# A change to a kernel

A Trainium2 kernel in raw Bass. Each change is traced through the code before it is run; then its result is given, and at the end why.

## The inputs

From the reference program:

~~~python
D_MODEL = 1024
BATCH = 1
SEQ = 1024
DEPTH = 1
HEAD_DIM = 64
N_SB_HEADS = 8
N_FOX_HEADS = 8
D_SB = N_SB_HEADS * HEAD_DIM
D_FOX = N_FOX_HEADS * HEAD_DIM
D_MIX = D_SB + D_FOX
D_IN = 3 * D_SB + 3 * D_FOX + D_MIX + N_FOX_HEADS
Q_BLOCK = 128
EPS = 1e-6
kernel_name = "hybrid_stickbreaking_fox_adaln"
_drawn_inputs = setup_inputs
def setup_inputs(seed: int = 0) -> dict:
    key = jax.random.key(seed)
    ks = jax.random.split(key, 12)
    x = jax.random.normal(ks[0], (BATCH, SEQ, D_MODEL), jnp.float32)
    c = jax.random.normal(ks[1], (BATCH, D_MODEL), jnp.float32)
    w_ada = jax.random.normal(ks[2], (DEPTH, D_MODEL, 3 * D_MODEL), jnp.float32) * (0.1 * D_MODEL ** -0.5)
    b_ada = jax.random.normal(ks[3], (DEPTH, 3 * D_MODEL), jnp.float32) * 0.02
    g_norm = 1.0 + 0.02 * jax.random.normal(ks[4], (DEPTH, D_MODEL), jnp.float32)
    w_in = jax.random.normal(ks[5], (DEPTH, D_MODEL, D_IN), jnp.float32) * (D_MODEL ** -0.5)
    b_f = (jnp.linspace(1.0, 6.0, N_FOX_HEADS, dtype=jnp.float32)[None, :]
           + 0.1 * jax.random.normal(ks[6], (DEPTH, N_FOX_HEADS), jnp.float32))
    g_grp = 1.0 + 0.02 * jax.random.normal(ks[7], (DEPTH, D_MIX), jnp.float32)
    w_out = jax.random.normal(ks[8], (DEPTH, D_MIX, D_MODEL), jnp.float32) * (D_MIX ** -0.5)
    g_final = 1.0 + 0.02 * jax.random.normal(ks[9], (D_MODEL,), jnp.float32)
    return {"x": x, "c": c, "w_ada": w_ada, "b_ada": b_ada, "g_norm": g_norm,
            "w_in": w_in, "b_f": b_f, "g_grp": g_grp, "w_out": w_out, "g_final": g_final}
def setup_inputs(seed=0):
    import zlib
    import numpy as np
    out = dict(_drawn_inputs(seed))
    spreads = {}
    factors = {'g_norm': 3.303, 'g_grp': 5.587, 'g_final': 2.848}
    for name, (base, spread) in spreads.items():
        noise = np.random.default_rng([zlib.crc32(name.encode()), seed]).standard_normal(out[name].shape)
        drawn = base * np.exp(spread * noise) if base else spread * noise
        out[name] = __import__('jax').numpy.asarray(drawn.astype(out[name].dtype))
    for name, factor in factors.items():
        out[name] = (out[name] * factor).astype(out[name].dtype)
    return out
~~~

## The kernel

This version passes the check below. Parts that the changes do not touch are left out, as marked.

~~~python
from contextlib import ExitStack
import numpy as np
import concourse.bass as bass
from concourse import mybir
def hybrid_trunk_kernel(nc, x, c, w_ada_t, b_ada_cols, g_norm_cols, w_in, b_f_col, g_grp_cols, w_out, g_final,
                        identity, out):
    fp32 = mybir.dt.float32
    fp32r = mybir.dt.float32r
    bf16 = mybir.dt.bfloat16
    ALU = mybir.AluOpType
    ACT = mybir.ActivationFunctionType
    P = 128
    SEQ, D = x.shape
    HD = 64
    DC = D // P
    TB = SEQ // P
    HALF = 512
    NHALF = SEQ // HALF
    N_TYPE = 512
    PAIRS = 2 * N_TYPE // P
    STEPS = 2 * TB
    UNITS = PAIRS * STEPS
    GROUPS = UNITS // 2
    EPS = 1e-6
    MASKED = -1e30
    SCALE = HD ** -0.5
    LOWEST = -3e38
    def is_sb(g):
        return (g // STEPS) % 2 == 0
    def unit(g):
        return g // STEPS, (g % STEPS) // TB, g % TB
    def pieces(g):
        n = (g % TB + 1) * P
        return [(a, min(a + HALF, n)) for a in range(0, n, HALF)]
    def tgroups(g):
        n = g % TB + 1
        return [(a, min(a + 4, n)) for a in range(0, n, 4)]
    def numbered(events):
        return {e: i + 1 for i, e in enumerate(events)}
    blocks = [(0, "q"), (0, "k"), (0, "v"), (-1, "f")]
    for p in range(PAIRS):
        if p + 1 < PAIRS:
            blocks += [(p + 1, "q"), (p + 1, "k"), (p, "g"), (p + 1, "v")]
        else:
            blocks += [(p, "g")]
    N_FIRST = 4
    units = [(0, "q", 0), (0, "k", 0), (0, "q", 1), (0, "k", 1)]
    units += [(p, kind, h) for p, kind in blocks[2:] for h in range(NHALF)]
    block_no = {b: i for i, b in enumerate(blocks)}
    unit_no = {u: i for i, u in enumerate(units)}
    def w_columns(p, kind):
        t, j = p % 2, p // 2
        if kind == "f":
            return w_in[:, 8 * N_TYPE:8 * N_TYPE + 8], 8
        base = 6 * N_TYPE + t * N_TYPE if kind == "g" else (3 * t + "qkv".index(kind)) * N_TYPE
        return w_in[:, base + P * j:base + P * (j + 1)], P
    all_units = list(range(UNITS))
    S_PIECE = numbered([(g, j) for g in all_units for j in range(len(pieces(g)))])
    SB_PIECE = numbered([(g, j) for g in all_units if is_sb(g) for j in range(len(pieces(g)))])
    FX_PIECE = numbered([(g, j) for g in all_units if not is_sb(g) for j in range(len(pieces(g)))])
    SB_UNIT = numbered([g for g in all_units if is_sb(g)])
    FX_UNIT = numbered([g for g in all_units if not is_sb(g)])
    piece_list = list(S_PIECE)
    def squares_step(p):
        return 3 if p == PAIRS - 1 else 4
    t_items = []
    for g in all_units + [UNITS]:
        p, i = g // STEPS, g % STEPS
        if g < UNITS and i == 0:
            t_items += [("V", p, 0), ("V", p, 1)]
        if g == UNITS or p >= 1 and i == squares_step(p):
            t_items.append(("SS", p - 1, 0))
        if g < UNITS:
            t_items += [("T", g, j) for j in range(len(tgroups(g)))]
    T_ITEM = numbered(t_items)
    T_HI = numbered([e for e in t_items if e[0] != "SS"])
    LO_UNITS = numbered([u for u in units if u[1] != "v"])
    LAST = PAIRS - 1
    Y_SPLIT = numbered([LAST - 1, LAST])
    jobs = [("w", h, m) for h in range(NHALF) for m in range(DC)]
    jobs += [("y", h, m) for m in range(LAST - 2) for h in range(NHALF)]
    job_steps = [(p, i) for p in (1, 3) for i in (1, 2, 4, 5, 7, 8, 10, 11)]
    job_steps += [(LAST - 2, i) for i in (1, 2, 3, 5, 6, 7, 9, 10, 11, 12)]
    JOB_AT = dict(zip(job_steps, range(len(jobs))))
    JOBS_BY = {p: sum(q <= p for q, _ in job_steps) for p in range(-1, PAIRS)}
    QUARTERS = 4
    QUARTER_AT = {(LAST - 1, 3 + 3 * k): k for k in range(QUARTERS)}
    STORED = 3
    sb_tiles = [(t + TB - STORED) % TB for t in range(TB)]
    sb_units = [(sb_tiles[t], h) for t, h in ((0, 0), (1, 0), (0, 1), (1, 1))]
    sb_units += [(t, h) for t in sb_tiles[2:] for h in range(2)]
    SB_FROM = 4
    SB_AT = {i: range((i - SB_FROM) * len(sb_units) // (STEPS - SB_FROM),
                      (i - SB_FROM + 1) * len(sb_units) // (STEPS - SB_FROM)) for i in range(SB_FROM, STEPS)}
    SB_NO = numbered(sb_units)
    X_AT = {1: (0, 1, 2), 3: (3,), 6: (4,)}
    x_tiles = x.rearrange("(t p) d -> t p d", p=P)
    out_tiles = out.rearrange("(t p) d -> t p d", p=P)
    ada_tiles = w_ada_t.rearrange("(n p) k -> n p k", p=P)
    wo_tiles = w_out.rearrange("(m p) n -> m p n", p=P)
    ctx = ExitStack()
    with ctx:
        def sb(name, shape, dt=fp32):
            return ctx.enter_context(nc.sbuf_tensor(name, shape, dt))
        def sem(name):
            return ctx.enter_context(nc.semaphore(name))
        y_dram = nc.dram_tensor("y_scratch", (PAIRS, P, SEQ), fp32, kind="Internal").ap()
        y_split_dram = nc.dram_tensor("y_split_scratch", (PAIRS, P, 2, SEQ), fp32, kind="Internal").ap()
        w_split_dram = nc.dram_tensor("w_split_scratch", (NHALF, 2, P, DC, HALF), fp32, kind="Internal").ap()
        c_dram = nc.dram_tensor("forget_scratch", (8, SEQ), fp32, kind="Internal").ap()
        sb_dram = nc.dram_tensor("sb_out_scratch", (TB, P, D), fp32, kind="Internal").ap()
        gate_dram = nc.dram_tensor("gate_scratch", (1, D), fp32, kind="Internal").ap()
# ... lines 113 to 117 left out
        stacks = sb("stacks", [P, 2, 2, 3, SEQ], fp32r)
# ... lines 119 to 122 left out
        U = [work[:, 0, :], work[:, 1, :]]
        R = [work[:, 2, :], work[:, 3, :]]
        CUM = [work[:, 4, :], work[:, 5, :]]
        VT = work[:, 6, :]
        O_T = work[:, 7, :]
        G_T = work[:, 8, :]
# ... lines 129 to 153 left out
        psum = ctx.enter_context(nc.psum_tensor("psum", [P, 8, 512], fp32))
        PROJ = [psum[:, 0, :], psum[:, 1, :]]
        SCORE = [psum[:, 2, :], psum[:, 3, :], psum[:, 4, :]]
        TRANS = [psum[:, 5, :], psum[:, 6, :]]
        OUT = psum[:, 7, :]
# ... lines 159 to 161 left out
        s_c = sem("s_c")
        s_csig = sem("s_csig")
        s_cact = sem("s_cact")
        s_ada = sem("s_ada")
        s_acol = sem("s_acol")
        s_ssx = sem("s_ssx")
        s_rv = sem("s_rv")
        s_rs = sem("s_rs")
        s_rn = sem("s_rn")
        s_xn = sem("s_xn")
        s_xt = sem("s_xt")
        s_hhi = sem("s_hhi")
        s_hf = sem("s_hf")
        s_hlo = sem("s_hlo")
        s_mask = sem("s_mask")
        s_maskb = sem("s_maskb")
        s_ones = sem("s_ones")
        s_wraw = sem("s_wraw")
        s_whi = sem("s_whi")
        s_wlo = sem("s_wlo")
        s_proj = sem("s_proj")
        s_phi = sem("s_phi")
        s_plo = sem("s_plo")
        s_f = sem("s_f")
        s_fa = sem("s_fa")
        s_cum = sem("s_cum")
        s_cumb = sem("s_cumb")
        s_score = sem("s_score")
        s_sig = sem("s_sig")
        s_scan = sem("s_scan")
        s_logit = sem("s_logit")
        s_max = sem("s_max")
        s_exp = sem("s_exp")
        s_inv = sem("s_inv")
        s_prob = sem("s_prob")
        s_t = sem("s_t")
        s_thi = sem("s_thi")
        s_tfree = sem("s_tfree")
        s_pv = sem("s_pv")
        s_pvs = sem("s_pvs")
        s_pvd = sem("s_pvd")
        s_y = sem("s_y")
        s_sq = sem("s_sq")
# ... lines 205 to 235 left out
        XBANK = [0, 1, 2, 3, 4, 5, 6, 7]
        def x_piece_bank(n):
            return XBANK[n] if n < 8 else XBANK[2 + (n - 8) % 6]
        def w_slot(b):
            return b % 2
        def y_parts(m):
            kind, j = m % 2, m // 2
            if kind == 0 and j < 3:
                flat = stacks[:, 0, :, :, :].rearrange("p h s n -> p (h s) n")
                return flat[:, 2 * j + 1, :], flat[:, 2 * j, :]
            if kind == 0:
                flat = v_stack[:, 0, :, :, :].rearrange("p h b n -> p h (b n)")
                return flat[:, 0, :], flat[:, 1, :]
            if j < 2:
                return tuple(w[:, j].rearrange("p c n -> p (c n)") for w in (w_hi, w_lo))
            return stacks[:, 1, j - 2, 1, :], stacks[:, 1, j - 2, 0, :]
        w_flat = w_raw[:].rearrange("p c n -> p (c n)")
        GATE_LAST = w_flat
        Z = [G_T, R[0], R[1], VT, CUM[0], G_T, R[0], R[1]]
        RES = Z[STORED:] + [U[1], O_T, U[0]]
        SQUARES = U[0]
        def gate_of(p):
            return GATE_LAST if p == LAST else G_T
        WA_SLOT = [6, 7, 8, 5]
        @block.sync
        def _(sp):
# ... lines 262 to 264 left out
            def load_w(b):
                p, kind = blocks[b]
                src, n = w_columns(p, kind)
                if b >= 1:
                    sp.wait_ge(s_wlo, b)
                sp.dma_start(w_raw[:, :, 0:n], src.rearrange("(c p) n -> p c n", p=P)).then_inc(s_wraw, 16)
            for n in range(2 * DC):
                if n == 3:
# ... lines 273 to 282 left out
            def load_gate(n):
                sp.dma_start(work[:, n % 4, :], ada_tiles[2 * DC + n]).then_inc(s_wg[n % 4], 16)
# ... lines 285 to 293 left out
            sp.dma_start(gate_dram.rearrange("a (b p) -> p (a b)", p=P), a_cols,
                         allow_slow_non_contiguous=True).then_inc(s_gst, 16)
            sp.wait_ge(s_f, 4)
            sp.dma_start(c_dram, CUM[0][0:8, :]).then_inc(s_cum, 16)
            def load_job(n):
# ... lines 299 to 313 left out
                src = wo_tiles[m] if kind == "w" else y_dram[m]
                sp.dma_start(R[slot][:, 0:HALF], src[:, cols]).then_inc(s_jld[slot], 16)
            def store_job(n):
                kind, half, m = jobs[n]
                slot = n % 2
                sp.wait_ge(s_jlo, n + 1)
                dst = (w_split_dram[half, :, :, m, :].rearrange("s p n -> p s n") if kind == "w"
                       else y_split_dram[m, :, :, half * HALF:(half + 1) * HALF])
                sp.dma_start(dst, R[slot].rearrange("p (s n) -> p s n", s=2)).then_inc(s_jst[slot], 16)
# ... lines 323 to 336 left out
            def load_x_again(n):
                if n == 0:
                    sp.wait_ge(s_ylo, Y_SPLIT[LAST - 1])
                    for slot in range(2):
                        sp.wait_ge(s_jst[slot], 16 * len(range(slot, len(jobs), 2)))
                    sp.wait_ge(s_prob, LAST * STEPS)
                if n == 3:
# ... lines 344 to 349 left out
            def store_z(n):
                sp.wait_ge(s_osb, SB_NO[sb_tiles[n], 1])
                sp.dma_start(sb_dram[n], Z[n]).then_inc(s_zst[n], 16)
# ... lines 353 to 388 left out
            def load_z(n):
                sp.wait_ge(s_zst[n], 16)
                sp.dma_start(RES[sb_tiles[n]], sb_dram[n]).then_inc(s_zld[n], 16)
# ... lines 392 to 403 left out
        def _(pool):
# ... lines 405 to 410 left out
            def split_w(b):
                if b >= 2:
                    pool.wait_ge(s_proj, unit_no[blocks[b - 2] + (1,)] + 1)
                pool.wait_ge(s_wraw, 16 * (b + 1))
                nc.gpsimd.tensor_scalar(w_hi[:, w_slot(b)], w_raw[:], 1.0, 1.0, ALU.mult, ALU.mult).then_inc(s_whi, 1)
                pool.wait_ge(s_whi, b + 1)
                nc.gpsimd.tensor_tensor(w_lo[:, w_slot(b)], w_raw[:], w_hi[:, w_slot(b)].bitcast(fp32),
                                        ALU.subtract).then_inc(s_wlo, 1)
            def do_job(n):
                kind, half, m = jobs[n]
                slot = n % 2
                piece, hi = R[slot][:, 0:HALF], R[slot][:, HALF:2 * HALF]
                pool.wait_ge(s_jld[slot], 16 * (n // 2 + 1))
                if kind == "w":
                    pool.wait_ge(s_grow, 16 * (half + 1))
                    nc.gpsimd.tensor_tensor(piece, piece, gate_half[:], ALU.mult).then_inc(s_jsc, 1)
                    pool.wait_ge(s_jsc, n + 1)
                nc.gpsimd.tensor_scalar(hi.bitcast(fp32r), piece, 1.0, 1.0, ALU.mult, ALU.mult).then_inc(s_jhi, 1)
                pool.wait_ge(s_jhi, n + 1)
                nc.gpsimd.tensor_tensor(piece.bitcast(fp32r), piece, hi, ALU.subtract).then_inc(s_jlo, 1)
            def split_quarter(k):
                width = SEQ // QUARTERS
                piece, hi = gate_half[:, 0:width], gate_half[:, width:2 * width]
                pool.wait_ge(s_qld, 16 * (k + 1))
                nc.gpsimd.tensor_scalar(hi.bitcast(fp32r), piece, 1.0, 1.0, ALU.mult, ALU.mult).then_inc(s_qhi, 1)
                pool.wait_ge(s_qhi, k + 1)
                nc.gpsimd.tensor_tensor(piece.bitcast(fp32r), piece, hi, ALU.subtract).then_inc(s_qlo, 1)
            def load_y_parts(m):
                if m == LAST - 2:
# ... lines 440 to 450 left out
                else:
                    pool.dma_start(stacks[:, 1, 0, 0:2, :], y_split_dram[m]).then_inc(s_ypl[m], 16)
            def load_wo(kind, half):
                rows = slice(kind * DC // 2, (kind + 1) * DC // 2)
                cols = slice(half * HALF, (half + 1) * HALF)
                pool.dma_start(h_lo[:, rows, cols], w_split_dram[half, 0, :, rows, :]).then_inc(s_wol[2 * kind + half], 16)
                pool.dma_start(h_hi[:, rows, cols], w_split_dram[half, 1, :, rows, :]).then_inc(s_wol[2 * kind + half], 16)
            split_w(0)
            split_w(1)
            for n in range(2 * DC):
# ... lines 461 to 463 left out
                nc.gpsimd.tensor_tensor(h_lo[:, d, cols], CUM[1][:, (n % 2) * HALF:(n % 2 + 1) * HALF],
                                        h_hi[:, d, cols].bitcast(fp32), ALU.subtract).then_inc(s_hlo, 1)
            split_w(2)
            split_w(3)
            def sb_probs(g):
                n = (g % TB + 1) * P
                pool.wait_ge(s_scan, SB_UNIT[g])
                nc.gpsimd.tensor_tensor(U[g % 2][:, 0:n - 1], U[g % 2][:, 0:n - 1], R[g % 2][:, 1:n],
                                        ALU.mult).then_inc(s_prob, 1)
            def fx_probs(g):
                n = (g % TB + 1) * P
                pool.wait_ge(s_inv, FX_UNIT[g])
                nc.gpsimd.tensor_scalar(U[g % 2][:, 0:n], U[g % 2][:, 0:n], row_inv[:, g % 2:g % 2 + 1], 1.0,
                                        ALU.mult, ALU.mult).then_inc(s_prob, 1)
            def gate_pair(p):
                pool.wait_ge(s_pvd, (p + 1) * STEPS // 2)
                pool.wait_ge(s_plo, LO_UNITS[p, "g", 1])
                nc.gpsimd.tensor_tensor(G_T, G_T, O_T, ALU.mult).then_inc(s_y, 1)
            def square_pair(p):
                pool.wait_ge(s_t, T_ITEM["V", p + 1, 1])
                nc.gpsimd.tensor_tensor(VT, O_T, O_T, ALU.mult).then_inc(s_sq, 1)
# ... lines 485 to 487 left out
            for g in range(UNITS):
# ... lines 489 to 511 left out
                if p == LAST:
                    if i == 2:
                        pool.wait_ge(s_proj, unit_no[p, "g", 0] + 1)
                        load_wo(0, 0)
                    if i == 4:
                        pool.wait_ge(s_proj, unit_no[p, "g", 1] + 1)
                        load_wo(0, 1)
                    if i == 6:
# ... lines 520 to 533 left out
        def _(act):
# ... lines 535 to 537 left out
            act.dma_start(g_grp_sb, g_grp_cols).then_inc(s_const, 16)
            act.dma_start(b_f_sb, b_f_col).then_inc(s_const, 16)
            act.wait_ge(s_c, 16)
            nc.scalar.activation(CUM[1], CUM[0], ACT.Sigmoid).then_inc(s_csig, 1)
            def x_squares(h):
                for t in range(4 * h, 4 * h + 4):
                    act.wait_ge(s_x[t % 4], 16 * (h + 1))
                    nc.scalar.activation(h_lo[:, t % 4 + 4, :] if h == 0 else pt_hi[:, 4 * (t % 2):4 * (t % 2) + 4, :],
                                         work[:, t % 4, :] if h == 0
                                         else work[:, t % 4, :].rearrange("p (a n) -> p a n", a=4), ACT.Square,
                                         accum_out=ss_x[:, t:t + 1]).then_inc(s_ssx, 1)
                    if h == 1 and t < 6:
                        act.wait_ge(s_ssx, t + 1)
                act.wait_ge(s_rv, h + 1)
                nc.scalar.activation(rms_s[:, 4 * h:4 * h + 4], rms_v[:, 4 * h:4 * h + 4], ACT.Sqrt).then_inc(s_rs, 1)
            def h_piece(n):
                th, d = n // DC, n % DC
                act.wait_ge(s_xt, n + 1)
                nc.scalar.activation(h_hi[:, d, th * HALF:(th + 1) * HALF], psum[:, x_piece_bank(n), :],
                                     ACT.Identity, scale=a_cols[:, d:d + 1],
                                     bias=ada[:, d:d + 1]).then_inc(s_hhi, 1)
            def proj_out(u):
                p, kind, th = units[u]
                bank = PROJ[u % 2]
                st = p % 2
                cols = slice(th * HALF, (th + 1) * HALF)
                act.wait_ge(s_proj, u + 1)
                if kind == "q":
                    nc.scalar.activation(stacks[0:HD, st, 0, 0, cols], bank[0:HD, :], ACT.Copy, scale=SCALE)
                    nc.scalar.activation(stacks[0:HD, st, 1, 0, cols], bank[HD:P, :], ACT.Copy,
                                         scale=SCALE).then_inc(s_phi, 1)
                elif kind == "k":
                    for a in range(2):
                        src = bank[a * HD:(a + 1) * HD, :]
                        nc.scalar.activation(stacks[0:HD, st, a, 1, cols], src, ACT.Copy)
                        last = nc.scalar.activation(stacks[HD:P, st, a, 1, cols], src, ACT.Copy)
                    last.then_inc(s_phi, 1)
                elif kind == "v":
                    if p >= 2:
                        act.wait_ge(s_tfree, T_ITEM["SS", p - 2, 0])
                    nc.scalar.activation(VT[:, cols], bank, ACT.Copy).then_inc(s_phi, 1)
                elif kind == "g":
                    if p == LAST:
                        act.wait_ge(s_wlo, len(blocks))
                    elif p >= 1:
                        act.wait_ge(s_yst, 16 * p)
                    nc.scalar.activation(gate_of(p)[:, cols], bank, ACT.Sigmoid).then_inc(s_phi, 1)
                else:
                    nc.scalar.activation(CUM[1][0:8, cols], bank[0:8, :], ACT.Abs, bias=b_f_sb).then_inc(s_phi, 1)
            def scores_out(g):
                for j, (a, e) in enumerate(pieces(g)):
                    if is_sb(g):
                        if j == 0 and g % STEPS < 2 and JOBS_BY[g // STEPS - 1] > 0:
                            n = JOBS_BY[g // STEPS - 1]
                            act.wait_ge(s_jst[g % 2], 16 * len(range(g % 2, n, 2)))
                        if j == 0 and g >= 2:
                            act.wait_ge(s_t, T_ITEM["T", g - 2, len(tgroups(g - 2)) - 1])
                        act.wait_ge(s_score, S_PIECE[g, j])
                        bank = SCORE[(S_PIECE[g, j] - 1) % 3][:, 0:e - a]
                        nc.scalar.activation(U[g % 2][:, a:e], bank, ACT.Sigmoid)
                        nc.scalar.activation(R[g % 2][:, a:e], bank, ACT.Sigmoid, scale=-1.0).then_inc(s_sig, 1)
                if not is_sb(g):
                    n = (g % TB + 1) * P
                    act.wait_ge(s_max, FX_UNIT[g])
                    nc.scalar.activation(U[g % 2][:, 0:n], U[g % 2][:, 0:n], ACT.Exp, bias=neg_max[:, g % 2:g % 2 + 1],
                                         accum_out=row_sum[:, g % 2:g % 2 + 1]).then_inc(s_exp, 1)
            def values_out(q):
                a = (q // (TB // 2)) % 2
                act.wait_ge(s_pv, q + 1)
                if q >= 2:
                    act.wait_ge(s_pvd, q - 1)
                nc.scalar.activation(o_shift[a * HD:(a + 1) * HD, q % 2, :], OUT[HD:P, 0:2 * P],
                                     ACT.Copy).then_inc(s_pvs, 1)
            def vt_out(p):
                for j in range(2):
                    n = T_ITEM["V", p, j]
                    act.wait_ge(s_t, n)
                    bank = TRANS[(n - 1) % 2].rearrange("p (b d) -> p b d", d=P)
                    for a in range(2):
                        last = nc.scalar.activation(v_stack[:, p % 2, a, 4 * j:4 * j + 4, 0:HD],
                                                    bank[:, :, a * HD:(a + 1) * HD], ACT.Copy)
                    last.then_inc(s_thi, 1)
            def pt_out(g):
                for j, (a, e) in enumerate(tgroups(g)):
                    n = T_ITEM["T", g, j]
                    act.wait_ge(s_t, n)
                    if j == 0 and g % 2 == 0 and g >= 2:
                        act.wait_ge(s_pv, g // 2)
                    bank = TRANS[(n - 1) % 2][:, 0:(e - a) * P].rearrange("p (b q) -> p b q", q=P)
                    nc.scalar.activation(pt_hi[:, a:e, (g % 2) * P:(g % 2 + 1) * P], bank,
                                         ACT.Copy).then_inc(s_thi, 1)
            def store(t):
                act.wait_ge(s_done, t + 1)
                act.dma_start(out_tiles[t], RES[t]).then_inc(s_store[t], 16)
            def final_square(t):
                act.wait_ge(s_fin, t + 1)
                nc.scalar.activation(pt_hi[:].rearrange("p a n -> p (a n)")[:, (t % 2) * D:(t % 2 + 1) * D], RES[t],
                                     ACT.Square, accum_out=ss_x[:, t:t + 1]).then_inc(s_fsq, 1)
                act.wait_ge(s_rv, 5 + t)
                nc.scalar.activation(row_sum[:, t % 2:t % 2 + 1], row_max[:, t % 2:t % 2 + 1],
                                     ACT.Sqrt).then_inc(s_rs, 1)
# ... lines 639 to 642 left out
            x_squares(1)
            proj_out(0)
            for n in range(DC, DC + 6):
                h_piece(n)
            proj_out(1)
            for n in range(DC + 6, 2 * DC):
                h_piece(n)
            for u in range(2, 2 * N_FIRST):
                proj_out(u)
            act.wait_ge(s_phi, 2 * N_FIRST)
            nc.scalar.activation(CUM[1][0:8, :], CUM[1][0:8, :], ACT.Exp, scale=-1.0).then_inc(s_fa, 1)
            act.wait_ge(s_fa, 1)
            nc.scalar.activation(CUM[1][0:8, :], CUM[1][0:8, :], ACT.Ln, bias=1.0).then_inc(s_fa, 1)
            act.wait_ge(s_ada, 3 * DC)
            scores_out(0)
            scores_out(1)
            for g in range(UNITS):
                p, i = g // STEPS, g % STEPS
                u = 2 * N_FIRST + 8 * p + i // 2
                if p == LAST and i == squares_step(p) + 1:
                    act.wait_ge(s_rv, 3)
                    nc.scalar.activation(rms_s[:, 0:TB], rms_v[:, 0:TB], ACT.Sqrt).then_inc(s_rs, 1)
                if g % 2 == 0 and g >= 2:
                    values_out(g // 2 - 1)
                if i == 0:
                    vt_out(p)
                pt_out(g)
                if g + 2 < UNITS:
                    scores_out(g + 2)
                if i % 2 == 1 and u < len(units):
                    proj_out(u)
            values_out(GROUPS - 1)
            act.wait_ge(s_rv, 4)
            nc.scalar.activation(rms_s[:, TB:2 * TB], rms_v[:, TB:2 * TB], ACT.Sqrt).then_inc(s_rs, 1)
            act.wait_ge(s_pv, GROUPS)
            for t in range(TB):
                final_square(t)
                if t >= 1:
                    store(t - 1)
            store(TB - 1)
        @block.vector
        def _(dve):
            refined = [0]
            def inverse_root(y, v, s, t, number):
                steps = refined[0]
                dve.wait_ge(s_rs, number)
                nc.vector.reciprocal(y, s).then_inc(s_rn, 1)
                dve.wait_ge(s_rn, steps + 1)
                nc.vector.tensor_tensor(t, y, y, ALU.mult).then_inc(s_rn, 1)
                dve.wait_ge(s_rn, steps + 2)
                nc.vector.tensor_tensor(t, t, v, ALU.mult).then_inc(s_rn, 1)
                dve.wait_ge(s_rn, steps + 3)
# ... lines 695 to 699 left out
            def mean_square(v, ss, n):
                nc.vector.tensor_scalar(v, ss, 1.0 / n, EPS, ALU.mult, ALU.add).then_inc(s_rv, 1)
            def normalise_x(h):
                dve.wait_ge(s_ssx, 4 * h + 4)
                mean_square(rms_v[:, 4 * h:4 * h + 4], ss_x[:, 4 * h:4 * h + 4], D)
                dve.wait_ge(s_rv, h + 1)
                inverse_root(rms_y[:, 4 * h:4 * h + 4], rms_v[:, 4 * h:4 * h + 4], rms_s[:, 4 * h:4 * h + 4],
                             rms_t[:, 4 * h:4 * h + 4], h + 1)
                for t in range(4):
                    nc.vector.tensor_scalar(work[:, t, :], work[:, t, :], rms_y[:, 4 * h + t:4 * h + t + 1], None,
                                            ALU.mult).then_inc(s_xn, 1)
# ... lines 711 to 715 left out
            def ada_column(n, stage, loaded, loads):
                dve.wait_ge(loaded, 16 * loads)
                junk = h_lo[:, n % 4, :] if n < 2 * DC else pt_lo[:, 4 * (n % 2):4 * (n % 2) + 4, :]
                if n >= 2 * DC:
                    stage = stage.rearrange("p (a n) -> p a n", a=4)
                c_act = CUM[0] if n < 2 * DC else CUM[0].rearrange("p (a n) -> p a n", a=4)
                if n >= 2:
                    dve.wait_ge(s_ada, n - 1)
                nc.vector.tensor_tensor_reduce(out=junk, in0=stage, in1=c_act, scale=1.0, scalar=0.0,
                                               op0=ALU.mult, op1=ALU.add,
                                               accum_out=ada[:, n:n + 1]).then_inc(s_ada, 1)
            for n in range(2 * DC):
                if n == 4:
                    normalise_x(0)
                ada_column(n, work[:, WA_SLOT[n % 4], :], s_wa[n % 4], n // 4 + 1)
            dve.wait_ge(s_const, 16 * 4)
            dve.wait_ge(s_ada, 2 * DC)
            nc.vector.tensor_tensor(ada[:, 0:2 * DC], ada[:, 0:2 * DC], b_ada_sb[:, 0:2 * DC],
                                    ALU.add).then_inc(s_acol, 1)
            dve.wait_ge(s_acol, 1)
            nc.vector.tensor_scalar(a_cols[:], ada[:, DC:2 * DC], 1.0, None, ALU.add).then_inc(s_acol, 1)
            dve.wait_ge(s_acol, 2)
            nc.vector.tensor_tensor(a_cols[:], a_cols[:], g_norm_sb, ALU.mult).then_inc(s_acol, 1)
            dve.wait_ge(s_acol, 3)
            def h_piece(n):
                dve.wait_ge(s_hhi, n + 1)
                if n >= 2:
                    dve.wait_ge(s_hlo, n - 1)
                d = n % DC
                nc.vector.tensor_scalar(CUM[1][:, (n % 2) * HALF:(n % 2 + 1) * HALF], psum[:, x_piece_bank(n), :],
                                        a_cols[:, d:d + 1], ada[:, d:d + 1], ALU.mult, ALU.add).then_inc(s_hf, 1)
            def proj_out(u):
                p, kind, th = units[u]
                bank = PROJ[u % 2]
                st = p % 2
                cols = slice(th * HALF, (th + 1) * HALF)
                if kind == "v":
                    return
                dve.wait_ge(s_phi, u + 1)
                if kind == "q":
                    for a in range(2):
                        last = nc.vector.scalar_tensor_tensor(
                            out=stacks[HD:P, st, a, 0, cols], in0=bank[a * HD:(a + 1) * HD, :], scalar=SCALE,
                            in1=stacks[0:HD, st, a, 0, cols].bitcast(fp32), op0=ALU.mult, op1=ALU.subtract)
                    last.then_inc(s_plo, 1)
                elif kind == "k":
                    for a in range(2):
                        for half in range(2):
                            last = nc.vector.tensor_tensor(
                                stacks[half * HD:(half + 1) * HD, st, a, 2, cols], bank[a * HD:(a + 1) * HD, :],
                                stacks[0:HD, st, a, 1, cols].bitcast(fp32), ALU.subtract)
                    last.then_inc(s_plo, 1)
                elif kind == "g":
                    gate = gate_of(p)[:, cols]
                    nc.vector.scalar_tensor_tensor(out=gate, in0=bank, scalar=g_grp_sb[:, p_col(p):p_col(p) + 1],
                                                   in1=gate, op0=ALU.mult, op1=ALU.mult).then_inc(s_plo, 1)
                else:
                    if th == 0:
                        nc.vector.tensor_scalar(bf_neg, b_f_sb, -1.0, None, ALU.mult).then_inc(s_f, 1)
                        dve.wait_ge(s_f, 1)
                    nc.vector.tensor_scalar(G_T[0:8, cols], bank[0:8, :], -1.0, bf_neg, ALU.mult,
                                            ALU.add).then_inc(s_plo, 1)
            def p_col(p):
                return (p % 2) * (PAIRS // 2) + p // 2
            def scores_out(g):
                n = (g % TB + 1) * P
                if is_sb(g):
                    dve.wait_ge(s_sig, SB_PIECE[g, len(pieces(g)) - 1])
                    nc.vector.tensor_tensor_scan(R[g % 2][:, 0:n][:, ::-1], R[g % 2][:, 0:n][:, ::-1],
                                                 R[g % 2][:, 0:n][:, ::-1], 1.0, ALU.mult,
                                                 ALU.bypass).then_inc(s_scan, 1)
                    return
                k = FX_UNIT[g]
                slot = g % 2
                if g % TB == 0:
                    dve.wait_ge(s_cumb, 32 * (g // (2 * STEPS) + 1))
                dve.wait_ge(s_t, T_ITEM["T", g - 2, len(tgroups(g - 2)) - 1])
                if k > 2:
                    dve.wait_ge(s_max, k - 2)
                for j, (a, e) in enumerate(pieces(g)):
                    dve.wait_ge(s_score, S_PIECE[g, j])
                    nc.vector.tensor_tensor_reduce(
                        out=U[slot][:, a:e], in0=SCORE[(S_PIECE[g, j] - 1) % 3][:, 0:e - a],
                        in1=CUM[unit(g)[1]][:, a:e], scale=1.0, scalar=LOWEST, op0=ALU.add, op1=ALU.max,
                        accum_out=row_max[:, 2 * slot + j:2 * slot + j + 1]).then_inc(s_logit, 1)
                dve.wait_ge(s_logit, FX_PIECE[g, len(pieces(g)) - 1])
                nc.vector.tensor_reduce(neg_max[:, slot:slot + 1], row_max[:, 2 * slot:2 * slot + len(pieces(g))],
                                        op=ALU.max, axis=mybir.AxisListType.X, negate=True).then_inc(s_max, 1)
            def inverse_sum(g):
                dve.wait_ge(s_exp, FX_UNIT[g])
                nc.vector.reciprocal(row_inv[:, g % 2:g % 2 + 1], row_sum[:, g % 2:g % 2 + 1]).then_inc(s_inv, 1)
            def values_out(q):
                a = (q // (TB // 2)) % 2
                qb = (2 * q) % TB
                dve.wait_ge(s_pvs, q + 1)
                if q % (STEPS // 2) == 0 and q > 0:
                    dve.wait_ge(s_sq, q // (STEPS // 2))
                nc.vector.tensor_tensor(O_T[a * HD:(a + 1) * HD, qb * P:(qb + 2) * P], OUT[0:HD, 0:2 * P],
                                        o_shift[a * HD:(a + 1) * HD, q % 2, :], ALU.add).then_inc(s_pvd, 1)
            def vt_out(p):
                for j in range(2):
                    n = T_ITEM["V", p, j]
                    dve.wait_ge(s_thi, T_HI["V", p, j])
                    bank = TRANS[(n - 1) % 2].rearrange("p (b d) -> p b d", d=P)
                    for a in range(2):
                        last = nc.vector.tensor_tensor(v_stack[:, p % 2, a, 4 * j:4 * j + 4, HD:P],
                                                       bank[:, :, a * HD:(a + 1) * HD],
                                                       v_stack[:, p % 2, a, 4 * j:4 * j + 4, 0:HD].bitcast(fp32),
                                                       ALU.subtract)
                    last.then_inc(s_tfree, 1)
            def squares_out(p):
                n = T_ITEM["SS", p, 0]
                dve.wait_ge(s_t, n)
                if p >= 2:
                    dve.wait_ge(s_tfree, T_ITEM["SS", p - 2, 0])
                cols = slice((p % 2) * TB, (p % 2 + 1) * TB)
                nc.vector.tensor_tensor(ss_o[:, cols], TRANS[(n - 1) % 2][:, 0:TB], ss_o[:, cols],
                                        ALU.add).then_inc(s_tfree, 1)
            def pt_out(g):
                for j, (a, e) in enumerate(tgroups(g)):
                    n = T_ITEM["T", g, j]
                    dve.wait_ge(s_thi, T_HI["T", g, j])
                    bank = TRANS[(n - 1) % 2][:, 0:(e - a) * P].rearrange("p (b q) -> p b q", q=P)
                    q0 = (g % 2) * P
                    nc.vector.tensor_tensor(pt_lo[:, a:e, q0:q0 + P], bank, pt_hi[:, a:e, q0:q0 + P].bitcast(fp32),
                                            ALU.subtract).then_inc(s_tfree, 1)
            def sb_part_out(n):
                t, h = sb_units[n]
                k = sb_tiles.index(t)
                half = Z[k][:, h * HALF:(h + 1) * HALF]
                dve.wait_ge(s_opb, n + 1)
                dve.wait_ge(s_xr[k], 16)
                nc.vector.scalar_tensor_tensor(out=half, in0=PROJ[n % 2], scalar=rms_y[:, t:t + 1], in1=half,
                                               op0=ALU.mult, op1=ALU.add).then_inc(s_osb, 1)
            def split_y(m, source):
                hi, lo = y_parts(m)
                n = Y_SPLIT[m]
                nc.vector.tensor_copy(hi, source).then_inc(s_yhi, 1)
                dve.wait_ge(s_yhi, n)
                nc.vector.tensor_tensor(lo, source, hi.bitcast(fp32), ALU.subtract).then_inc(s_ylo, 1)
            for n in range(DC):
                h_piece(n)
# ... lines 858 to 875 left out
            nc.vector.scalar_tensor_tensor(out=a_cols[:], in0=ada[:, 2 * DC:3 * DC], scalar=1.0,
                                           in1=b_ada_sb[:, 2 * DC:3 * DC], op0=ALU.add,
                                           op1=ALU.add).then_inc(s_gate, 1)
            dve.wait_ge(s_plo, LO_UNITS[-1, "f", 1])
            nc.vector.tensor_scalar(G_T[0:8, :], G_T[0:8, :], 0.0, None, ALU.max).then_inc(s_f, 1)
            dve.wait_ge(s_f, 2)
# ... lines 882 to 886 left out
            for g in range(UNITS):
                p, i = g // STEPS, g % STEPS
                if g + 1 < UNITS and not is_sb(g + 1):
                    inverse_sum(g + 1)
                u = 2 * N_FIRST + 8 * p + i // 2
                if p == LAST and i > SB_FROM:
                    for n in range(SB_AT[i].start - (i == SB_FROM + 1), SB_AT[i].stop):
                        sb_part_out(n)
                if g % 2 == 0 and g >= 2:
                    values_out(g // 2 - 1)
                if i == 0:
                    vt_out(p)
                if p >= 1 and i == squares_step(p):
                    squares_out(p - 1)
                    if p == LAST:
                        dve.wait_ge(s_tfree, T_ITEM["SS", LAST - 1, 0])
                        mean_square(rms_v[:, 0:TB], ss_o[:, 0:TB], N_TYPE)
                if p == LAST and i == squares_step(p) + 1:
                    inverse_root(rms_y[:, 0:TB], rms_v[:, 0:TB], rms_s[:, 0:TB], rms_t[:, 0:TB], 3)
                pt_out(g)
                if p == LAST and i == 1:
                    dve.wait_ge(s_y, LAST)
                    split_y(LAST - 1, G_T)
                if g + 2 < UNITS:
                    scores_out(g + 2)
                if i % 2 == 1 and u < len(units):
                    proj_out(u)
            values_out(GROUPS - 1)
            dve.wait_ge(s_pvd, GROUPS)
            dve.wait_ge(s_plo, LO_UNITS[LAST, "g", 1])
            nc.vector.tensor_tensor(GATE_LAST, GATE_LAST, O_T, ALU.mult).then_inc(s_y, 1)
            dve.wait_ge(s_y, PAIRS)
            split_y(LAST, GATE_LAST)
            squares_out(LAST)
            dve.wait_ge(s_tfree, T_ITEM["SS", LAST, 0])
            mean_square(rms_v[:, TB:2 * TB], ss_o[:, TB:2 * TB], N_TYPE)
            dve.wait_ge(s_rv, 4)
            inverse_root(rms_y[:, TB:2 * TB], rms_v[:, TB:2 * TB], rms_s[:, TB:2 * TB], rms_t[:, TB:2 * TB], 4)
            def add_parts(t):
                dve.wait_ge(s_op, t + 1)
                if sb_tiles.index(t) < STORED:
                    dve.wait_ge(s_zld[sb_tiles.index(t)], 16)
                elif t == 0:
                    dve.wait_ge(s_osb, len(sb_units))
                tile = RES[t].rearrange("p (a n) -> p a n", a=2)
                nc.vector.scalar_tensor_tensor(out=tile, in0=psum[:, 2 * (t % 4):2 * (t % 4) + 2, :],
                                               scalar=rms_y[:, TB + t:TB + t + 1], in1=tile, op0=ALU.mult,
                                               op1=ALU.add).then_inc(s_fin, 1)
            def mean_of_tile(t):
                dve.wait_ge(s_fsq, t + 1)
                mean_square(row_max[:, t % 2:t % 2 + 1], ss_x[:, t:t + 1], D)
            def final_norm(t):
                slot = t % 2
                inverse_root(row_inv[:, slot:slot + 1], row_max[:, slot:slot + 1], row_sum[:, slot:slot + 1],
                             neg_max[:, slot:slot + 1], 5 + t)
                nc.vector.scalar_tensor_tensor(out=RES[t], in0=RES[t], scalar=row_inv[:, slot:slot + 1],
                                               in1=CUM[1], op0=ALU.mult, op1=ALU.mult).then_inc(s_done, 1)
# ... lines 944 to 952 left out
        def _(pe):
            pe.wait_ge(s_id, 16)
            pe.wait_ge(s_xn, 4)
            def transpose_x(n):
                th, d = n // DC, n % DC
                if n >= 8:
                    pe.wait_ge(s_xn, 8)
                    pe.wait_ge(s_hf, n - 5)
                for t in range(4):
                    last = nc.tensor.transpose(psum[:, x_piece_bank(n), t * P:(t + 1) * P],
                                               work[:, t, d * P:(d + 1) * P], ident[:])
                last.then_inc(s_xt, 1)
            def proj(u, first, last_chunk):
                p, kind, th = units[u]
                b = block_no[p, kind]
                bank = PROJ[u % 2]
                cols = slice(th * HALF, (th + 1) * HALF)
                if first == 0:
# ... lines 971 to 973 left out
                    if u >= 2:
                        before = units[u - 2]
                        if before[1] == "v":
                            pe.wait_ge(s_phi, u - 1)
                        else:
                            pe.wait_ge(s_plo, LO_UNITS[before])
                for c_ in range(first, last_chunk):
                    hi = w_hi[:, w_slot(b), c_, :]
# ... lines 982 to 985 left out
                if last_chunk == DC:
                    last.then_inc(s_proj, 1)
            def scores(g):
                p, a, qb = unit(g)
                q = stacks[:, p % 2, a, 0, qb * P:(qb + 1) * P]
                if g % STEPS == 0:
                    pe.wait_ge(s_plo, LO_UNITS[p, "k", 1])
                for j, (c0, c1) in enumerate(pieces(g)):
                    n = S_PIECE[g, j]
# ... lines 995 to 1005 left out
                    if diagonal:
                        last = nc.tensor.matmul(bank[:, c1 - c0 - P:c1 - c0], ident_bf[:],
                                                mask_bf[:, 0 if is_sb(g) else 1, :], start=False, stop=True)
                    last.then_inc(s_score, 1)
            def next_bank(item):
                n = T_ITEM[item]
                if n > 2:
                    pe.wait_ge(s_tfree, n - 2)
                return TRANS[(n - 1) % 2]
            def transpose_v(p):
                pe.wait_ge(s_phi, unit_no[p, "v", 1] + 1)
                for j in range(2):
                    bank = next_bank(("V", p, j))
                    for k in range(4):
                        last = nc.tensor.transpose(bank[:, k * P:(k + 1) * P],
                                                   VT[:, (4 * j + k) * P:(4 * j + k + 1) * P], ident[:])
                    last.then_inc(s_t, 1)
            def transpose_probs(g):
                pe.wait_ge(s_prob, g + 1)
                for j, (a, e) in enumerate(tgroups(g)):
                    bank = next_bank(("T", g, j))
                    for k in range(a, e):
                        last = nc.tensor.transpose(bank[:, (k - a) * P:(k - a + 1) * P],
                                                   U[g % 2][:, k * P:(k + 1) * P], ident[:])
                    last.then_inc(s_t, 1)
            def sum_squares(p):
                pe.wait_ge(s_sq, p + 1)
                bank = next_bank(("SS", p, 0))
                squares = SQUARES if p == LAST else VT
                for t in range(TB):
                    last = nc.tensor.matmul(bank[:, t:t + 1], squares[:, t * P:(t + 1) * P], ones[:], start=True, stop=True)
                last.then_inc(s_t, 1)
            def values(q):
                p, a, qb = unit(2 * q)
                g = 2 * q + 1
                pe.wait_ge(s_tfree, T_ITEM["T", g, len(tgroups(g)) - 1])
                if q >= 1:
                    pe.wait_ge(s_pvd, q)
                for k in range(qb + 2):
                    c0 = 0 if k <= qb else P
                    for n, src in enumerate((pt_hi, pt_lo)):
                        last = nc.tensor.matmul(OUT[:, c0:2 * P], v_stack[:, p % 2, a, k, :], src[:, k, c0:2 * P],
                                                start=(k == 0 and n == 0), stop=(k == qb + 1 and n == 1))
                last.then_inc(s_pv, 1)
            def out_products(bank, kind, t, half, pairs):
                for j in pairs:
                    m = kind * (PAIRS // 2) + j
                    hi, lo = y_parts(2 * j + kind)
                    yh, yl = hi[:, t * P:(t + 1) * P], lo[:, t * P:(t + 1) * P]
                    cols = slice(half * HALF, (half + 1) * HALF)
                    for k, (y_, w_) in enumerate(((yh, h_hi), (yh, h_lo), (yl, h_hi))):
                        last = nc.tensor.matmul(psum[:, bank, :], y_, w_[:, m, cols], start=(j == 0 and k == 0),
                                                stop=(j == PAIRS // 2 - 1 and k == 2))
                return last
            def sb_part(n):
# ... lines 1061 to 1068 left out
                if n < 2:
                    pe.wait_ge(s_plo, LO_UNITS[LAST, "g", n])
                else:
                    pe.wait_ge(s_osb, n - 1)
                out_products(n % 2, 0, t, half, range(PAIRS // 2)).then_inc(s_opb, 1)
            def fx_part(t, pairs):
                if pairs[0] == 0:
                    if t == 0:
# ... lines 1077 to 1080 left out
                        pe.wait_ge(s_wol[3], 32)
                        pe.wait_ge(s_osb, len(sb_units))
                    if t >= 4:
                        pe.wait_ge(s_fin, t - 3)
# ... lines 1085 to 1088 left out
                if pairs[-1] == PAIRS // 2 - 1:
                    last.then_inc(s_op, 1)
            for n in range(DC):
                transpose_x(n)
# ... lines 1093 to 1130 left out
def kernel(x, c, w_ada, b_ada, g_norm, w_in, b_f, g_grp, w_out, g_final):
    import concourse.bacc as bacc
    from concourse.bass_utils import run_bass_kernel_spmd
    def columns(v):
        return np.ascontiguousarray(np.asarray(v).reshape(-1, 128).T)
# ... lines 1136 to 1151 left out
    args = [nc.dram_tensor(n, a.shape, mybir.dt.from_np(a.dtype), kind="ExternalInput").ap()
            for n, a in arrays.items()]
    out = nc.dram_tensor("out_x", (seq, d), mybir.dt.float32, kind="ExternalOutput").ap()
# ... lines 1155 to 1158 left out
~~~

## The check

Each version is built for the chip and then run in the instruction-level simulator with its race detector on. The run must end, and the outputs must be finite and agree with the reference within bounds. A version can fail by a data race, a semaphore race, a deadlock, NaN or inf, wrong values, a read of memory that it has not written, or a refusal by the build. The simulator fills memory that was never written with NaN and refuses most reads of bytes that still belong to an earlier tile.

## Change 1, to the kernel above

~~~diff
--- before.py
+++ after.py
@@ -48,6 +48,7 @@
     units += [(p, kind, h) for p, kind in blocks[2:] for h in range(NHALF)]
     block_no = {b: i for i, b in enumerate(blocks)}
     unit_no = {u: i for i, u in enumerate(units)}
+    k_units = [i for i, u in enumerate(units) if u[1] == "k"]
     def w_columns(p, kind):
         t, j = p % 2, p // 2
         if kind == "f":
@@ -79,8 +80,7 @@
     Y_SPLIT = numbered([LAST - 1, LAST])
     jobs = [("w", h, m) for h in range(NHALF) for m in range(DC)]
     jobs += [("y", h, m) for m in range(LAST - 2) for h in range(NHALF)]
-    job_steps = [(p, i) for p in (1, 3) for i in (1, 2, 4, 5, 7, 8, 10, 11)]
-    job_steps += [(LAST - 2, i) for i in (1, 2, 3, 5, 6, 7, 9, 10, 11, 12)]
+    job_steps = [(p, i) for p in (1, 3, 5) for i in (1, 2, 5, 6, 8, 9, 10, 12)]
     JOB_AT = dict(zip(job_steps, range(len(jobs))))
     JOBS_BY = {p: sum(q <= p for q, _ in job_steps) for p in range(-1, PAIRS)}
     QUARTERS = 4
@@ -180,6 +180,7 @@
         s_whi = sem("s_whi")
         s_wlo = sem("s_wlo")
         s_proj = sem("s_proj")
+        s_phk = sem("s_phk")
         s_phi = sem("s_phi")
         s_plo = sem("s_plo")
         s_f = sem("s_f")
@@ -556,22 +557,27 @@
                 nc.scalar.activation(h_hi[:, d, th * HALF:(th + 1) * HALF], psum[:, x_piece_bank(n), :],
                                      ACT.Identity, scale=a_cols[:, d:d + 1],
                                      bias=ada[:, d:d + 1]).then_inc(s_hhi, 1)
-            def proj_out(u):
+            def proj_out(u, first=True, second=True):
                 p, kind, th = units[u]
                 bank = PROJ[u % 2]
                 st = p % 2
                 cols = slice(th * HALF, (th + 1) * HALF)
-                act.wait_ge(s_proj, u + 1)
+                if first:
+                    act.wait_ge(s_proj, u + 1)
+                if kind == "k":
+                    for a in range(2):
+                        src = bank[a * HD:(a + 1) * HD, :]
+                        if a == 0 and first or a == 1 and second:
+                            nc.scalar.activation(stacks[0:HD, st, a, 1, cols], src, ACT.Copy)
+                            nc.scalar.activation(stacks[HD:P, st, a, 1, cols], src,
+                                                 ACT.Copy).then_inc(s_phi if a else s_phk, 1)
+                    return
+                if not first:
+                    return
                 if kind == "q":
                     nc.scalar.activation(stacks[0:HD, st, 0, 0, cols], bank[0:HD, :], ACT.Copy, scale=SCALE)
                     nc.scalar.activation(stacks[0:HD, st, 1, 0, cols], bank[HD:P, :], ACT.Copy,
                                          scale=SCALE).then_inc(s_phi, 1)
-                elif kind == "k":
-                    for a in range(2):
-                        src = bank[a * HD:(a + 1) * HD, :]
-                        nc.scalar.activation(stacks[0:HD, st, a, 1, cols], src, ACT.Copy)
-                        last = nc.scalar.activation(stacks[HD:P, st, a, 1, cols], src, ACT.Copy)
-                    last.then_inc(s_phi, 1)
                 elif kind == "v":
                     if p >= 2:
                         act.wait_ge(s_tfree, T_ITEM["SS", p - 2, 0])
@@ -670,7 +676,9 @@
                 if g + 2 < UNITS:
                     scores_out(g + 2)
                 if i % 2 == 1 and u < len(units):
-                    proj_out(u)
+                    proj_out(u, second=False)
+                if i % 2 == 0 and 2 * N_FIRST < u < len(units) + 1:
+                    proj_out(u - 1, first=False)
             values_out(GROUPS - 1)
             act.wait_ge(s_rv, 4)
             nc.scalar.activation(rms_s[:, TB:2 * TB], rms_v[:, TB:2 * TB], ACT.Sqrt).then_inc(s_rs, 1)
@@ -744,12 +752,28 @@
                 d = n % DC
                 nc.vector.tensor_scalar(CUM[1][:, (n % 2) * HALF:(n % 2 + 1) * HALF], psum[:, x_piece_bank(n), :],
                                         a_cols[:, d:d + 1], ada[:, d:d + 1], ALU.mult, ALU.add).then_inc(s_hf, 1)
-            def proj_out(u):
+            def proj_out(u, first=True, second=True):
                 p, kind, th = units[u]
                 bank = PROJ[u % 2]
                 st = p % 2
                 cols = slice(th * HALF, (th + 1) * HALF)
                 if kind == "v":
+                    return
+                if kind == "k":
+                    for a in range(2):
+                        if a == 0 and first or a == 1 and second:
+                            if a == 0:
+                                dve.wait_ge(s_phk, k_units.index(u) + 1)
+                            else:
+                                dve.wait_ge(s_phi, u + 1)
+                            for half in range(2):
+                                last = nc.vector.tensor_tensor(
+                                    stacks[half * HD:(half + 1) * HD, st, a, 2, cols], bank[a * HD:(a + 1) * HD, :],
+                                    stacks[0:HD, st, a, 1, cols].bitcast(fp32), ALU.subtract)
+                            if a == 1:
+                                last.then_inc(s_plo, 1)
+                    return
+                if not first:
                     return
                 dve.wait_ge(s_phi, u + 1)
                 if kind == "q":
@@ -757,13 +781,6 @@
                         last = nc.vector.scalar_tensor_tensor(
                             out=stacks[HD:P, st, a, 0, cols], in0=bank[a * HD:(a + 1) * HD, :], scalar=SCALE,
                             in1=stacks[0:HD, st, a, 0, cols].bitcast(fp32), op0=ALU.mult, op1=ALU.subtract)
-                    last.then_inc(s_plo, 1)
-                elif kind == "k":
-                    for a in range(2):
-                        for half in range(2):
-                            last = nc.vector.tensor_tensor(
-                                stacks[half * HD:(half + 1) * HD, st, a, 2, cols], bank[a * HD:(a + 1) * HD, :],
-                                stacks[0:HD, st, a, 1, cols].bitcast(fp32), ALU.subtract)
                     last.then_inc(s_plo, 1)
                 elif kind == "g":
                     gate = gate_of(p)[:, cols]
@@ -910,7 +927,9 @@
                 if g + 2 < UNITS:
                     scores_out(g + 2)
                 if i % 2 == 1 and u < len(units):
-                    proj_out(u)
+                    proj_out(u, second=False)
+                if i % 2 == 0 and 2 * N_FIRST < u < len(units) + 1:
+                    proj_out(u - 1, first=False)
             values_out(GROUPS - 1)
             dve.wait_ge(s_pvd, GROUPS)
             dve.wait_ge(s_plo, LO_UNITS[LAST, "g", 1])
~~~

### Trace

**Step 1. Hunks in order.**
- `k_units`: indices of the "k" units.
- `job_steps`: two literal lists become one, which changes `JOB_AT` and `JOBS_BY`. These place the jobs that use `R[0]`/`R[1]`, `s_jld`, `s_jhi`, `s_jlo`, `s_jst`, `w_split_dram` and `y_split_dram`.
- `s_phk`: a new semaphore.
- Scalar `proj_out`: gains `first`/`second`. A "k" unit is split into head 0 (increments `s_phk`) and head 1 (increments `s_phi`), on PROJ banks 0/1 and `stacks[..., a, 1, cols]`.
- Scalar main loop: first half at odd i, second half at the next even i.
- Vector `proj_out`: same split; head 0 waits `s_phk`, head 1 waits `s_phi` and increments `s_plo`. The old "k" branch is removed.
- Vector main loop: same two calls.

**Step 2. Which unit each step handles.** PAIRS = 8, STEPS = 16, LAST = 7, and `units` has 8 + 56 + 2 = 66 entries. Within pair p < 7, u = 8 + 8p + i//2 gives q0, q1, k0, k1, g0, g1, v0, v1 at i = 1, 3, 5, 7, 9, 11, 13, 15. At i = 6, u - 1 = 8 + 8p + 2 is k0. At i = 8, u - 1 is k1. At p = 0, i = 0, u = 8 fails `2 * N_FIRST < u`. At p = 7, i = 4, u = 66 passes `< 67`, and u - 1 = 65 is a "g" unit that leaves by `if not first: return`. No index goes out of range, and no half is lost or done twice.

**Step 3. Do the semaphore numbers still match?** `k_units` begins 1, 3, 10, 11, 18. The scalar queue increments `s_phk` once per k unit in that order, and `k_units.index(u) + 1` gives 1, 2, 3, 4. `s_phi` still gets one increment per unit: k0 at step 6, k1 at step 8, g0 at step 9, so `u + 1` holds. `s_plo` follows the same order, so `LO_UNITS` holds. The prologue calls use both defaults as True and issue both heads. The counts are consistent.

**Step 4. Is the data behind each new read complete?** Vector head 0 reads `stacks[0:HD, st, 0, 1, cols]`, written by the scalar copy before the one carrying `s_phk`. The Trainium skill's page on PSUM describes the scalar and vector queues as strict FIFO, and the increment fires on completion of the later copy. Head 1 waits `s_phi`, carried by the later head-1 copy. The operands are the former ones, so no new legality question arises.

**Step 5. Can the two engines meet in a PROJ bank?** After `s_phk`, vector may read `bank[0:64]` while scalar reads `bank[64:128]`. These are quadrants 0-1 against 2-3. The Trainium skill's page on PSUM states that different quadrants of one bank may be accessed together and were measured clean. The next writer, `proj` of u + 2, waits `pe.wait_ge(s_plo, LO_UNITS[before])`, whose increment sits on head 1's last vector subtraction, behind the `s_phi` wait and behind head 0's work. The bank is protected.

**Step 6. Does the delay of `s_plo` for k0 and k1 trap the tensor queue?** The increment moves from the end of step 5 to the end of step 6, and from 7 to 8. The next pair's first scores need k1, which now arrives at step 8 of 16. The tensor loop placing `proj(u + 2)` is left out. The scalar and vector streams visit the halves in the same order after `scores_out(g + 2)`, so those two form no cycle. The tensor side cannot be settled from the print.

**Step 7. Do the new job steps still cover the jobs?** `jobs` is not changed. The "w" part has NHALF × DC = 2 × 8 = 16 entries. The "y" part has `range(LAST - 2)` = 5 values of m times 2 halves = 10. The total is 26.
- Old list: 2 pairs × 8 steps = 16, then 10 at pair 5, giving 26.
- New list: 3 pairs (1, 3, 5) × 8 steps (1, 2, 5, 6, 8, 9, 10, 12) = 24.

`dict(zip(job_steps, range(len(jobs))))` stops at the shorter input without complaint. Its values are 0..23. First trip: job 0 at (1, 1). Middle: job 8 at (3, 1). Last: job 23 at (5, 12). Jobs 24 and 25, `("y", 0, 4)` and `("y", 1, 4)`, have no step.

**Step 8. Who waits for jobs 24 and 25?** `store_job(n)` is the printed place that increments `s_jst[slot]`, by 16 per job with slot = n % 2. With 24 jobs, each slot receives 12 stores, so each semaphore reaches 192. In `load_x_again(0)`:
`sp.wait_ge(s_jst[slot], 16 * len(range(slot, len(jobs), 2)))`.
For slot 0, `len(range(0, 26, 2))` = 13 and the bound is 208. For slot 1, `len(range(1, 26, 2))` = 13, also 208. Neither value is reached. This wait counts from `len(jobs)`, whereas the scalar wait counts from `JOBS_BY`, which is 24 after pair 5 and asks 192. The scalar wait therefore passes.

**Step 9. Could left-out lines issue the two jobs?** The sync and pool loops consulting `JOB_AT` are not printed. The former list matched 26 exactly, and with every job already at a step, a further issue of jobs 24 and 25 would have repeated them. Nothing printed supplies another source.

**Step 10. What follows from the blocked sync queue?** It stops in `load_x_again(0)` at the slot-0 wait. The x reloads behind it never issue, so `sb_part_out` stays at `dve.wait_ge(s_xr[k], 16)`. `s_osb` then does not advance and the tensor queue stops at `pe.wait_ge(s_osb, n - 1)`. Separately, `y_split_dram[4]` is never written. A load of it could read unwritten memory, but `load_y_parts` for that m is left out, so whether it stops first on a semaphore is unseen.

**Step 11. Other effects of the job steps.** Moving jobs within pairs 1, 3 and 5 keeps them in stick-breaking or forget pairs as before, since all three are odd. In those pairs U holds the logits and R is free. Step 12 was already used in pair 5. No new conflict appears in the print.

**Step 12. Weighing.** The k split closes on its semaphores and quadrants. The job list is two entries short, and the sync queue requires 13 stores per slot where 12 occur. That is certain on every schedule, while the unwritten read is only possible. The forecast is a hang, found by the simulator stopping.

Verdict before the run: it deadlocks (chance of passing: 3 in 100).

### Result

The version deadlocked.

~~~text
DeadlockException: Deadlock detected!
simulate(): machine quiescent with 11 timeline(s) still parked — deadlock:
  Core 0: PL is stuck at I-999 (EventSemaphore, just before kernel.py:447): s_jst0 (Sem166) is 192 and must be >= 208. Everything found on this core that adds to it has run; SP I-293 (DMACopy, kernel.py:323) is the last in program order.
  Core 0: DVE is stuck at I-4040 (TensorTensor, kernel.py:857): s_thi (Sem146) is 185 and must be >= 186. ACT I-2412 (Activation, kernel.py:633) would add 1, but ACT is stuck at it; 22 more instructions would add to it.
  Core 0: SP is stuck at I-329 (EventSemaphore, just before kernel.py:350): s_ylo (Sem155) is 0 and must be >= 1. DVE I-4044 (TensorTensor, kernel.py:872) would add 1, but comes 2 instructions after I-4040, where DVE is stuck; 1 more instruction would add to it.
  Core 0: ACT is stuck at I-2412 (Activation, kernel.py:633): s_t (Sem145) is 191 and must be >= 192. PE I-8471 (Matmult, kernel.py:1047) would add 1, but comes 2 instructions after I-8469, where PE is stuck; 24 more instructions would add to it.
  Core 0: PE is stuck at I-8469 (EventSemaphore, just before kernel.py:1047): s_prob (Sem144) is 113 and must be >= 114. PL I-10
~~~

## Trying a fix

Steps 7 and 8 found this: 24 steps for 26 jobs, so `s_jst0` ends at 192 against 208. The message puts PL at that wait, likely in `load_y_parts`; SP has stopped earlier, at `s_ylo`. Pair 5 needs ten steps, in order; 3 and 11 return there.

~~~diff
--- before.py
+++ after.py
@@ -81,5 +81,6 @@
     jobs = [("w", h, m) for h in range(NHALF) for m in range(DC)]
     jobs += [("y", h, m) for m in range(LAST - 2) for h in range(NHALF)]
-    job_steps = [(p, i) for p in (1, 3, 5) for i in (1, 2, 5, 6, 8, 9, 10, 12)]
+    job_steps = [(p, i) for p in (1, 3) for i in (1, 2, 5, 6, 8, 9, 10, 12)]
+    job_steps += [(LAST - 2, i) for i in (1, 2, 3, 5, 6, 8, 9, 10, 11, 12)]
     JOB_AT = dict(zip(job_steps, range(len(jobs))))
     JOBS_BY = {p: sum(q <= p for q, _ in job_steps) for p in range(-1, PAIRS)}
~~~

The list has 16 + 10 = 26 entries, so each slot gets 13 stores and `s_jst` can reach 208; `JOBS_BY[5]` becomes 26 and the scalar wait follows. Against the passing kernel, pair 5 moves only job 21, from step 7 to 8, and jobs 24 and 25 keep steps 11 and 12. The left-out job loop and a hidden race in pair 7 or the tail remain the risks; the stalled run had already reached pair 7, which weighs for a pass. Chance of passing: 90 in 100.

The patched version passed the check.

The run confirms that 16 + 10 = 26 job steps let every wait be met, with the k split kept; the patched version was not run on a chip. The patch cures the fault. It gives up the uniform eight steps in pair 5, where jobs 24 and 25 return to steps 11 and 12. "likely in `load_y_parts`" rests on left-out lines. No other printed list is short.

## Why change 1 failed

The rule comes from the code and the message: a wait for a count needs enough increments in the program itself, and `zip` drops without complaint the jobs that have no step. Before the change, 16 + 10 steps matched the 26 jobs, so every bound counted from `len(jobs)` was reached. A chip would hang too: the Trainium skill's page on debugging hangs names an unsatisfiable semaphore wait as a usual cause.

The trace in hindsight. The forecast of a hang was right. Steps 7 and 8 decided it.

Step 10 is false on where the queues stop. "It stops in `load_x_again(0)` at the slot-0 wait": SP is parked on `s_ylo`, which the code asks for before that wait. "`sb_part_out` stays at `dve.wait_ge(s_xr[k], 16)`": DVE is parked on `s_thi`, likely in `pt_out`. "the tensor queue stops at `pe.wait_ge(s_osb, n - 1)`": PE is parked on `s_prob`. The head of the chain is a Pool wait in left-out lines.

Steps 6 and 9 rested on left-out lines. The first result settles step 9 for job 24: all that adds to `s_jst0` has run, and it stands at 192. The message gives no count for job 25, which is in the other slot. The patched version, which keeps the k split, settles step 6 in the simulator. The possible unwritten read of `y_split_dram[4]` does not arise there, since all 26 jobs are scheduled.

To carry over. When a schedule list is rewritten and zipped with a work list, count both, since `zip` drops the surplus silently; then compare each wait bound taken from the work list with the increments actually scheduled.
